# A change to a kernel

A Trainium2 kernel in raw Bass. Each change is traced through the code before it is run; then its result is given, and at the end why.

## The inputs

From the reference program:

~~~python
D_MODEL = 1024
BATCH = 1
SEQ = 256
DEPTH = 1
CHUNK = 64
Q_BLOCK = 2 * CHUNK
HEAD_DIM = 64
CONV_CH = 256
CONV_W = 3
SB_HEADS = 6
FOX_HEADS = 6
SB_DIM = SB_HEADS * HEAD_DIM
FOX_DIM = FOX_HEADS * HEAD_DIM
D_MIX = CONV_CH + SB_DIM + FOX_DIM
D_IN = 3 * CONV_CH + 3 * SB_DIM + 3 * FOX_DIM + FOX_HEADS
N_MOD = 6
N_EXPERTS = 32
TOP_K = 4
D_EXPERT = D_MODEL
SWIGLU_ALPHA = 1.702
SWIGLU_LIMIT = 7.0
EPS = 1e-6
DEPTH_2 = 2
CTX_LEN = 256
GRID_W = 64
NA_HEADS = 6
NA_WIN_ROWS = 8
NA_WIN_COLS = 16
GLA_HEADS = 4
GLA_DK = 32
GLA_DV = 64
GLA_RANK = 16
GLA_GATE_NORM = 16.0
GLA_CHUNK = 64
GQA_Q_HEADS = 6
GQA_KV_HEADS = 2
GQA_REP = GQA_Q_HEADS // GQA_KV_HEADS
Q_BLOCK_2 = 128
ROPE_THETA = 10000.0
ROPE_AXIS_PAIRS = HEAD_DIM // 4
FFN_HIDDEN = ((8 * D_MODEL + 3 * 256 - 1) // (3 * 256)) * 256
NA_W = NA_HEADS * HEAD_DIM
GLA_KW = GLA_HEADS * GLA_DK
GLA_VW = GLA_HEADS * GLA_DV
GQA_QW = GQA_Q_HEADS * HEAD_DIM
GQA_KVW = GQA_KV_HEADS * HEAD_DIM
LN_EPS = 1e-5
def setup_inputs(seed=0):
    out = dict(first_inputs(seed))
    for name, value in second_inputs(seed + 1).items():
        if name != "x":
            out[name + "_2"] = value
    return out
def setup_inputs(seed=0):
    import zlib
    import numpy as np
    out = dict(_drawn_inputs(seed))
    spreads = {}
    factors = {'sb_q_g': 5.863,
     'sb_k_g': 6.691,
     'fox_q_g': 6.221,
     'fox_k_g': 4.97,
     'router_b': 3.468,
     'b_mlp1': 8.0,
     'b_mlp2': 8.0,
     'ctx_2': 4.228,
     'b_ada_2': 5.556,
     'na_rpb_2': 64.0,
     'gla_wa2_2': 6.472,
     'gla_ba_2': 45.082,
     'gla_norm_w_2': 8.0,
     'gqa_qnorm_w_2': 8.0,
     'gqa_knorm_w_2': 8.0}
    for name, (base, spread) in spreads.items():
        noise = np.random.default_rng([zlib.crc32(name.encode()), seed]).standard_normal(out[name].shape)
        drawn = base * np.exp(spread * noise) if base else spread * noise
        out[name] = jnp.asarray(drawn.astype(out[name].dtype))
    for name, factor in factors.items():
        out[name] = (out[name] * factor).astype(out[name].dtype)
    return out
~~~

## The kernel

This version passes the check below. Parts that the changes do not touch are left out, as marked.

~~~python
from contextlib import ExitStack, contextmanager
import numpy as np
import concourse.bass as bass
from concourse import mybir
F32 = mybir.dt.float32
F32R = mybir.dt.float32r
U32 = mybir.dt.uint32
I32 = mybir.dt.int32
ALU = mybir.AluOpType
ACT = mybir.ActivationFunctionType
AX_X = mybir.AxisListType.X
P = 128
D = 1024
KC = D // P
S = 256
HD = 64
HEADS = 6
CONV = 256
EXPERTS = 32
TOPK = 4
HIDDEN = 2816
FC = HIDDEN // P
# ... lines 23 to 29 stand in the diff
EPS_RMS = 1e-6
EPS_LN = 1e-5
ALPHA = (2.0 * LAYERS) ** 0.25
NEG = -1e30
SWIGLU_LIMIT = 7.0
SWIGLU_ALPHA = 1.702
PARTS = 2
PIECES = ((0, 6), (6, 11))
SLOTS = 4
CW = 256
# ... lines 40 to 47 left out
def shape_tables():
    i = np.arange(P)
    f = np.float32
    t = {
# ... lines 52 to 55 left out
        "halves": (i[:, None] // 64 == i[None, :] // 64).astype(f),
        "headmask": ((i[:, None] // GDK == np.arange(GH)[None, :]) * GDK ** -0.5).astype(f),
        "headdiag": (i[:, None] // GDK == np.arange(GH * GDV)[None, :] // GDV).astype(f),
# ... lines 59 to 65 stand in the diff
    strict = i[None, :] < i[:, None]
    t["causal"] = np.concatenate([z, np.where(causal, 0, NEG)], 1).astype(f)
    t["strictneg"] = np.concatenate([z, np.where(strict, 0, NEG)], 1).astype(f)
    t["strict01"] = np.concatenate([z + 1, strict], 1).astype(f)
    c, k = i % 64, np.arange(64)
    lo = np.clip(c - 8, 0, 48)
# ... lines 72 to 92 left out
    return np.concatenate(list(t.values()), axis=1)
def pack(parts):
    at, where = 0, {}
# ... lines 96 to 98 left out
    return np.ascontiguousarray(np.concatenate(list(parts.values()), axis=1)), where
def feature_columns(v):
    return np.asarray(v).reshape(-1, P).T
def row(v):
    return np.tile(np.asarray(v).reshape(1, -1), (P, 1))
def packed_vectors(a):
    v = {
        "c": feature_columns(a["c"][0]),
        "cc": np.stack([feature_columns(a["c_2"][0]), feature_columns(a["c_ctx_2"])], 2).reshape(P, -1),
        "norm1_g": feature_columns(a["norm1_g"][0]),
        "norm2_g": feature_columns(a["norm2_g"][0]),
# ... lines 110 to 117 stand in the diff
        "f_b": row(a["fox_f_b"][0]),
        "sb_q_g": row(a["sb_q_g"][0]), "sb_k_g": row(a["sb_k_g"][0]),
# ... lines 120 to 140 left out
        self.sem, self.base, self.count = sem, 0, 0
    def one(self):
        self.count += 1
        return 1
    def at(self, n):
        return self.base + n
class Builder:
    def __init__(self, nc, dram, where):
        self.nc, self.dram, self.where = nc, dram, where
        self.ctx = ExitStack()
        self.counters = []
        self.names = {}
    def sb(self, name, shape, dt=F32, ctx=None):
        self.names[name] = self.names.get(name, 0) + 1
        if self.names[name] > 1:
            name += f"_{self.names[name]}"
        return (ctx or self.ctx).enter_context(self.nc.sbuf_tensor(name, shape, dt))
    def counter(self, name):
        s = Counter(self.ctx.enter_context(self.nc.semaphore(name)))
        self.counters.append(s)
        return s
# ... lines 162 to 167 left out
    def vec(self, name):
        at, n = self.where[name]
        return self.vecs[:, at:at + n]
    def tab(self, name):
        at, n = self.twhere[name]
        return self.tables[:, at:at + n]
    def allocate(self):
        nc = self.nc
        self.bank = [self.ctx.enter_context(nc.psum_tensor(f"bank{i}", [P, 512], F32)) for i in range(8)]
        self.ring = self.sb("ring", [P, SLOTS, KC, CW])
        self.landed = [self.ctx.enter_context(nc.semaphore(f"landed{i}")) for i in range(SLOTS)]
# ... lines 179 to 186 left out
        self.pe_ready = self.counter("pe_ready")
        self.dve_ready = self.counter("dve_ready")
# ... lines 189 to 197 left out
        self.turned = self.counter("turned")
# ... lines 199 to 202 left out
        self.gate_ready = self.counter("gate_ready")
# ... lines 204 to 209 left out
        self.tables = self.sb("tables", [P, self.dram["tables"].shape[1]])
# ... lines 211 to 217 left out
    def plan_chunks(self):
        d, plan, shape = self.dram, [], []
        def add(a, k0, kn, c0, width):
            half = (kn + 1) // 2
# ... lines 222 to 234 left out
        self.n_moe = len(plan)
# ... lines 236 to 258 left out
        self.next_use = 0
    def refill(self, sp, chunks):
        end = min(self.next_issue + chunks, self.issue_end)
        for n in range(self.next_issue, end):
            if n >= SLOTS:
                counter, value = self.free_at[n - SLOTS]
                sp.wait_ge(counter.sem, value)
            for (kk, cc), src in self.plan[n]:
                sp.dma_start(self.ring[:, n % SLOTS, kk, cc], src).then_inc(self.landed[n % SLOTS], 16)
        self.next_issue = end
    def plan_use(self, groups, whole=()):
        v, split, first = self.sums_ready.count, self.lo_ready.count, self.next_use
# ... lines 271 to 284 left out
        first = self.next_use
# ... lines 286 to 289 left out
        return dict(first=first, x0=x0, chunks=x1 - x0, bias=bias, nv=nv)
# ... lines 291 to 297 left out
    def side_step(self, pe, side, step):
        x, quarter = step // 4, step % 4
        nv, n = side["nv"], side["first"] + x
        w, landed = self.slot(n)
        cond = self.cond if nv == 1 else self.cond_pair
        if quarter == 0:
# ... lines 304 to 306 left out
            pe.wait_ge(self.landed[n % SLOTS], landed)
# ... lines 308 to 312 left out
    def side_last(self, pe, side):
        pe.wait_ge(self.rows_taken.sem, self.rows_taken.at(side["chunks"]))
        self.side_turn(side, side["chunks"] - 1).then_inc(self.rows_turned.sem, self.rows_turned.one())
    def side_copy(self, eng, copy, side, x):
        eng.wait_ge(self.rows_summed.sem, self.rows_summed.at(x + 1))
# ... lines 318 to 320 left out
        nv, c0, c1 = side["nv"], 2 * side["x0"], 2 * (side["x0"] + side["chunks"])
# ... lines 322 to 329 left out
    def split_buffers(self, name, depth, ctx):
        return [self.sb(f"{name}_{part}", [P, depth, KC, CW], F32R, ctx=ctx) for part in ("whi", "wlo")]
# ... lines 332 to 334 left out
        src, landed = self.slot(first + x)
# ... lines 336 to 343 left out
        src, _ = self.slot(first + x)
# ... lines 345 to 364 left out
        nv, c, pair = 1, self.cond[:, :, :], self.cond_pair[:, :, :]
        src, src_pair = (self.vec(x).rearrange("p (k v) -> p k v", k=KC) for x in ("c", "cc"))
# ... lines 367 to 408 left out
            def _(sp):
                self.refill(sp, chunks)
    def rms_modulate(self, gain, shift, scale):
        nc = self.nc
        total = self.bank[0][:, 0:S]
# ... lines 414 to 433 left out
            def _(pe):
                for k in range(KC):
                    pe.wait_ge(self.dve_ready.sem, self.dve_ready.at(k + 1))
                    mm = nc.tensor.matmul(total, self.tab("ones")[:, 0:P], self.h[:, k, S:2 * S],
                                          start=(k == 0), stop=(k == KC - 1))
                mm.then_inc(self.pe_ready.sem, self.pe_ready.one())
# ... lines 440 to 466 left out
        chunks = len(layout)
# ... lines 468 to 530 left out
            def _(dve):
                for i in nth:
                    self.split_low(dve, bufs, n, i, nth[i])
                    if i == 0:
                        self.input_low(dve, x, width)
            @block.sync
            def _(sp):
                self.refill(sp, chunks)
# ... lines 539 to 548 left out
                        mm = nc.tensor.transpose(self.bank[g % 8][0:rows, P * b:P * b + P], src, self.tab("ident"))
                    mm.then_inc(self.pe_ready.sem, self.pe_ready.one())
            @block.scalar
            def _(act):
                for g in range(0, len(jobs), 2):
                    sources, rows, dst = jobs[g]
                    act.wait_ge(self.pe_ready.sem, self.pe_ready.at(g + 1))
                    nc.scalar.copy(dst, self.bank[g % 8][0:rows, 0:P * len(sources)])\
                        .then_inc(self.act_ready.sem, self.act_ready.one())
            @block.vector
            def _(dve):
                for g in range(1, len(jobs), 2):
                    sources, rows, dst = jobs[g]
                    dve.wait_ge(self.pe_ready.sem, self.pe_ready.at(g + 1))
                    nc.vector.tensor_copy(dst, self.bank[g % 8][0:rows, 0:P * len(sources)])\
                        .then_inc(self.dve_ready.sem, self.dve_ready.one())
    def attention(self, units, name, side=None):
        nc = self.nc
        count = len(units)
        ident = self.tab("ident")
# ... lines 569 to 616 left out
                def _(sp):
                    self.refill(sp, side["chunks"])
# ... lines 619 to 721 left out
            def _(act):
                for i in range(4):
                    self.split_high(act, bufs, n, i)
                    if i == 0:
                        self.input_high(act, x, width)
# ... lines 727 to 745 left out
            def _(sp):
                self.refill(sp, 4)
# ... lines 748 to 787 left out
    def conv_and_gates(self, tok, conv, vpad, ctx):
# ... lines 789 to 794 left out
        side = self.plan_side(SIDES1["conv"], "b_ada", 1)
# ... lines 796 to 799 left out
        with self.stage() as block:
# ... lines 801 to 824 left out
            def _(sp):
                self.refill(sp, side["chunks"])
# ... lines 827 to 863 left out
            def _(dve):
# ... lines 865 to 873 left out
                for t in range(2):
                    for kind in range(2):
# ... lines 876 to 879 left out
                        nc.vector.reduce_sum(ms[:, t, kind, :], v, AX_X).then_inc(step.sem, step.one())
# ... lines 881 to 893 left out
                for t in range(2):
                    for kind in range(2):
# ... lines 896 to 900 left out
                        for q in range(2):
                            g = self.vec(("sb_" if kind == 0 else "fox_") + ("q_g" if q == 0 else "k_g"))
                            dst = v[:, 6 * q:6 * q + 6, :] if kind == 0 else fox[:, t, 6 * q:6 * q + 6, 0:HD]
# ... lines 904 to 937 left out
            def _(pe):
                for c in range(4):
                    pe.wait_ge(self.dve_ready.sem, self.dve_ready.at(c + 1))
                    nc.tensor.matmul(self.bank[c][:, :], self.tab("halves"),
                                                       sq[:, 2 * c:2 * c + 2, :], start=True, stop=True)\
                                                           .then_inc(self.pe_ready.sem, self.pe_ready.one())
# ... lines 944 to 952 left out
    def experts(self):
        with ExitStack() as ctx:
            comb = self.sb("moe_comb", [P, 2, EXPERTS], ctx=ctx)
            comb_t = self.sb("moe_comb_t", [EXPERTS, S], ctx=ctx)
# ... lines 957 to 965 stand in the diff
            self.mixture(comb_t, b2, ctx)
    def route(self, comb, comb_t, b2, ctx):
# ... lines 968 to 978 left out
        place_t = self.sb("rt_place_t", [EXPERTS, S], ctx=ctx)
        n_own = self.sb("rt_n_own", [EXPERTS, 1], ctx=ctx)
        after = self.sb("rt_after", [EXPERTS, 1], ctx=ctx)
# ... lines 982 to 993 stand in the diff
        side = self.plan_side((0, FRONT2), "b_ada0", 2)
        with self.stage() as block:
            @block.sync
            def _(sp):
                self.load(sp, b2[:, :], self.dram["b_mlp2"][0])
                self.refill(sp, side["chunks"])
                sp.wait_ge(self.loaded, self.n_loaded)
            @block.tensor
            def _(pe):
# ... lines 1003 to 1007 left out
                for x, (t, half) in enumerate(pieces):
# ... lines 1009 to 1011 left out
                    mm.then_inc(self.turned.sem, self.turned.one())
# ... lines 1013 to 1017 left out
                    mm = nc.tensor.transpose(self.bank[1][0:EXPERTS, P * t:P * t + P], comb[:, t, :], self.tab("ident"))
# ... lines 1019 to 1032 left out
                for t in range(2):
                    c = slice(P * t, P * t + P)
                    nc.tensor.matmul(tables[:, 0, t, 0:ITEMW], place_t[:, c], owns[:, :], start=True, stop=False)
# ... lines 1036 to 1061 stand in the diff
                        .then_inc(step.sem, step.one())
                dve.wait_ge(step.sem, step.count)
# ... lines 1064 to 1095 left out
                nc.vector.tensor_copy(comb_t[:, :], self.bank[1][0:EXPERTS, 0:S]).then_inc(step.sem, step.one())
                dve.wait_ge(self.pe_ready.sem, self.pe_ready.at(3))
                nc.vector.tensor_scalar(n_own[:, :], among[:, S - 1:S], 0.5, None, ALU.is_gt).then_inc(step.sem, step.one())
# ... lines 1099 to 1107 left out
                nc.vector.tensor_tensor(begin[:, :], ends, n_own[:, :], ALU.subtract).then_inc(step.sem, step.one())
                dve.wait_ge(step.sem, step.count)
                nc.vector.tensor_scalar(owns[:, :], items, begin[:, :], None, ALU.is_ge).then_inc(step.sem, step.one())
# ... lines 1111 to 1116 left out
                nc.vector.tensor_tensor(less[:, :], less[:, :], owns[:, :], ALU.mult)\
                    .then_inc(self.dve_ready.sem, self.dve_ready.one())
# ... lines 1119 to 1133 stand in the diff
                for x, (t, half) in enumerate(pieces):
                    act.wait_ge(self.turned.sem, self.turned.at(x + 1))
                    nc.scalar.copy(self.turned_h[:, t, 512 * half:512 * half + 512], self.bank[4 + x][:, :])\
# ... lines 1137 to 1141 left out
                e.then_inc(self.act_ready.sem, self.act_ready.one())
                for x in range(side["chunks"]):
# ... lines 1144 to 1353 stand in the diff
            def _(dve):
                for d in range(KC):
                    nc.vector.scalar_tensor_tensor(self.res[:, d, 0:S], acc(d), self.mod[:, 5, d, 0:1],
                                                   self.res[:, d, 0:S], ALU.mult, ALU.add)
            @block.sync
            def _(sp):
                self.refill(sp, SLOTS)
# ... lines 1361 to 1376 left out
    def layer_norm(self, width, gain, bias, l):
        nc = self.nc
        total, spread = self.bank[0][:, 0:width], self.bank[1][:, 0:width]
# ... lines 1380 to 1385 left out
                    mm = nc.tensor.matmul(total, self.tab("ones")[:, 0:P], self.res[:, k, 0:width],
                                          start=(k == 0), stop=(k == KC - 1))
# ... lines 1388 to 1390 left out
                    mm = nc.tensor.matmul(spread, self.tab("ones")[:, 0:P], self.h[:, k, 0:width],
                                          start=(k == 0), stop=(k == KC - 1))
# ... lines 1393 to 1425 left out
    def feed_forward(self, width, vectors):
        nc = self.nc
        fp = FC // PARTS
        with ExitStack() as ctx:
            hid = [self.sb(f"ff_hid_{part}", [P, fp, width], F32R, ctx=ctx) for part in ("hi", "lo")]
            sig = self.sb("ff_sig", [P, 2, width], ctx=ctx)
# ... lines 1432 to 1434 left out
            total = PARTS * (fp + outs)
            lows, highs = self.lo_ready.count, self.hi_ready.count
            n = self.plan_use([1] * total)
            for part in range(PARTS):
                at = part * (fp + outs)
                with self.stage() as block:
                    @block.tensor
                    def _(pe):
                        for f in range(fp):
# ... lines 1444 to 1446 left out
                            for side in range(2):
                                hi, lo = (b[:, (at + f) % 2, :, P * side:P * side + P] for b in bufs)
# ... lines 1449 to 1457 left out
                    def _(act):
# ... lines 1459 to 1461 left out
                        for f in range(fp):
# ... lines 1463 to 1466 left out
                            nc.scalar.activation(sig[:, f % 2, :], self.bank[2 * (f % 4)][:, 0:width], ACT.Sigmoid)\
                                .then_inc(self.gate_ready.sem, self.gate_ready.one())
                    @block.vector
                    def _(dve):
# ... lines 1471 to 1476 left out
                        for f in range(fp):
                            self.split_low(dve, bufs, n, at + f + 1, highs + at + f + 2 - self.hi_ready.base)
                            s = sig[:, f % 2, :]
                            dve.wait_ge(self.gate_ready.sem, self.gate_ready.at(f + 1))
# ... lines 1481 to 1486 left out
                            nc.vector.tensor_copy(hid[0][:, f, :], s).then_inc(step.sem, step.one())
# ... lines 1488 to 1491 left out
                    def _(sp):
                        self.refill(sp, fp)
# ... lines 1494 to 1509 left out
                    def _(act):
                        for m in range(at + 1, min(at + outs + 1, total)):
                            self.split_high(act, bufs, n, m)
# ... lines 1513 to 1526 left out
                    def _(sp):
                        self.refill(sp, outs)
# ... lines 1529 to 1532 left out
            def _(sp):
                self.load(sp, bias[:, :, :, :], self.dram["na_bias"][l])
                sp.wait_ge(self.loaded, self.n_loaded)
            @block.vector
            def _(dve):
                dve.wait_ge(self.loaded, self.n_loaded)
                mask = self.tab("colneg").unsqueeze(1).to_broadcast([P, HEADS * 4, 64])
                for t in range(2):
                    v = bias[:, t, :, :].rearrange("p h (r c) -> p (h r) c", c=64)
                    nc.vector.tensor_tensor(v, v, mask, ALU.add)
    def linear_and_norms(self, tok, vz, tiles, asking, l):
        nc = self.nc
        side = self.plan_side(SIDES[l]["norms"], f"b_ada{l}", 2)
# ... lines 1546 to 1561 left out
            def _(pe):
                for step in range(4 * side["chunks"]):
                    self.side_step(pe, side, step)
                self.side_last(pe, side)
            @block.sync
            def _(sp):
                self.refill(sp, side["chunks"])
# ... lines 1569 to 1655 left out
                def _(pool):
                    nc.gpsimd.memset(wa[:, :, :], 0.0).then_inc(self.pool_ready.sem, self.pool_ready.one())
                    nc.gpsimd.memset(cum[:, :, :, 0:1], 0.0).then_inc(self.pool_ready.sem, self.pool_ready.one())
                    pool.wait_ge(self.pool_ready.sem, self.pool_ready.at(2))
                @block.tensor
                def _(pe):
                    pe.wait_ge(self.loaded, self.n_loaded)
                    for e in range(2):
                        mm = nc.tensor.matmul(self.bank[e][:, :], wa[:, e, :], lr, start=True, stop=True)
                    mm.then_inc(self.pe_ready.sem, self.pe_ready.one())
# ... lines 1666 to 1696 left out
                            nc.vector.tensor_tensor_scan(cum[:, e, s, 1:S + 1], self.tab("ones"),
                                                                  gate[:, e, S * s:S * s + S], 0.0, ALU.mult, ALU.add)\
# ... lines 1699 to 1703 left out
                    def _(sp):
                        self.refill(sp, side["chunks"])
# ... lines 1706 to 1758 left out
        side = self.plan_side(SIDES[l][f"stream{s}"], f"b_ada{l}", 2)
# ... lines 1760 to 1869 left out
                def _(sp):
                    self.refill(sp, side["chunks"])
# ... lines 1872 to 1982 left out
            def _(sp):
                self.load(sp, self.dram["out"], self.res[:, :, 0:S])
                sp.wait_ge(self.loaded, self.n_loaded)
# ... lines 1986 to 2016 left out
~~~

## The check

Each version is built for the chip and then run in the instruction-level simulator with its race detector on. The run must end, and the outputs must be finite and agree with the reference within bounds. A version can fail by a data race, a semaphore race, a deadlock, NaN or inf, wrong values, a read of memory that it has not written, or a refusal by the build. The simulator fills memory that was never written with NaN and refuses most reads of bytes that still belong to an earlier tile.

## Change 1, to the kernel above

~~~diff
--- before.py
+++ after.py
@@ -23,7 +23,8 @@
 LAYERS = 2
 GH, GDK, GDV = 4, 32, 64
 KV_HEADS = 2
-PLACES = P
+PLACES = 64
+PAIR = 2 * PLACES
 ITEMS = EXPERTS + TOPK * S // PLACES
 ITEMW = ITEMS + ITEMS % 2 + 2
 LEVELS = (128, 64, 32, 16, 8, 4, 2, 1)
@@ -59,7 +60,8 @@
         "iota": np.tile(np.arange(ITEMW, dtype=f), (P, 1)),
         "places": np.tile(np.arange(1, PLACES + 1, dtype=f), (P, 1)),
         "line": i.astype(f)[:, None],
-        "line1": (i + 1).astype(f)[:, None],
+        "line4": np.tile(4 * i.astype(f)[:, None], (1, P)),
+        "quarter": np.repeat((i[:, None] - np.arange(4)[None, :]).astype(f), PLACES, axis=1),
     }
     z = np.zeros((P, P), f)
     causal = i[None, :] <= i[:, None]
@@ -110,8 +112,7 @@
         "out_norm_g": feature_columns(a["out_norm_g"][0]),
         "b_ada": feature_columns(a["b_ada"][0]),
         "conv_w": a["conv_w"][0].reshape(3, 2, P).transpose(2, 1, 0).reshape(P, 6),
-        "b_glu": a["b_mlp1"][0][:, ::2].reshape(EXPERTS * KC, P).T,
-        "b_lin": a["b_mlp1"][0][:, 1::2].reshape(EXPERTS * KC, P).T,
+        "b_mlp1": a["b_mlp1"][0].reshape(4 * EXPERTS, 512),
         "router_b": row(a["router_b"][0]),
         "router_w": a["router_w"][0].reshape(KC, P, EXPERTS).transpose(1, 0, 2).reshape(P, -1),
         "w_f": a["w_in"][0][:, 3072:3078].reshape(KC, P, 6).transpose(1, 0, 2).reshape(P, -1),
@@ -957,9 +958,9 @@
             b2 = self.sb("moe_b2", [EXPERTS, D], ctx=ctx)
             self.item_place = self.sb("moe_item_place", [P, 2, ITEMW], ctx=ctx)
             self.item_gate = self.sb("moe_item_gate", [P, 2, ITEMW], ctx=ctx)
+            self.item_row = self.sb("moe_item_row", [P, ITEMW], ctx=ctx)
             self.item_expert = self.sb("moe_item_expert", [1, ITEMW], I32, ctx=ctx)
-            self.n_items = self.sb("moe_n_items", [1, 1], I32, ctx=ctx)
-            self.put_back = self.sb("moe_put_back", [P, ITEMS, S], mybir.dt.bfloat16, ctx=ctx)
+            self.n_pairs = self.sb("moe_n_pairs", [1, 1], I32, ctx=ctx)
             self.turned_h = self.sb("moe_turned_h", [P, 2, D], ctx=ctx)
             with ExitStack() as inner:
                 self.route(comb, comb_t, b2, inner)
@@ -982,12 +983,14 @@
         begin = self.sb("rt_begin", [EXPERTS, 1], ctx=ctx)
         owns = self.sb("rt_owns", [EXPERTS, ITEMW], ctx=ctx)
         less = self.sb("rt_less", [EXPERTS, ITEMW], ctx=ctx)
+        pairs = self.sb("rt_pairs", [1, 1], ctx=ctx)
         raw = self.bank[0][:, 0:2 * EXPERTS].rearrange("p (t e) -> p t e", e=EXPERTS)
         rw = self.vec("router_w").rearrange("p (k e) -> p k e", e=EXPERTS)
         among = self.bank[2][0:EXPERTS, 0:S]
         ends = self.bank[2][0:EXPERTS, S:S + 1]
         tables = self.bank[3][:, 0:256].rearrange("p (a t i) -> p a t i", a=2, t=2)
-        ids, total = self.bank[3][0:1, 256:256 + ITEMW], self.bank[3][0:1, 320:321]
+        ids, used = self.bank[3][0:1, 256:256 + ITEMW], self.bank[3][0:1, 320:320 + ITEMW]
+        first_rows = self.bank[3][:, 384:384 + ITEMW]
         items = self.tab("iota")[0:EXPERTS, :]
         upto, ones = self.tab("upto"), self.tab("ones")
         pieces = [(t, half) for t in range(2) for half in range(2)]
@@ -1036,26 +1039,17 @@
                     nc.tensor.matmul(tables[:, 0, t, 0:ITEMW], ones[0:EXPERTS, 0:P], less[:, :], start=False, stop=True)
                     nc.tensor.matmul(tables[:, 1, t, 0:ITEMW], comb_t[:, c], owns[:, :], start=True, stop=True)
                 nc.tensor.matmul(ids, self.tab("line")[0:EXPERTS, :], owns[:, :], start=True, stop=True)
-                nc.tensor.matmul(total, n_own[:, :], ones[0:EXPERTS, 0:1], start=True, stop=True)\
+                nc.tensor.matmul(used, ones[0:EXPERTS, 0:1], owns[:, :], start=True, stop=True)
+                nc.tensor.matmul(first_rows, self.tab("line4")[0:EXPERTS, :], owns[:, :], start=True, stop=True)\
                     .then_inc(self.pe_ready.sem, self.pe_ready.one())
-                pe.wait_ge(self.dve_ready.sem, self.dve_ready.at(6))
-                for g in range(ITEMS // 2):
-                    if g >= 3:
-                        pe.wait_ge(self.dve_ready.sem, self.dve_ready.at(6 + g - 2))
-                    for i in (2 * g, 2 * g + 1):
-                        for t in range(2):
-                            c0 = S * (i % 2) + P * t
-                            mm = nc.tensor.matmul(self.bank[g % 3][:, c0:c0 + P],
-                                                  self.item_place[:, t, i:i + 1].to_broadcast([P, P]),
-                                                  self.tab("ident"), start=True, stop=True)
-                    mm.then_inc(self.pe_ready.sem, self.pe_ready.one())
-                    if 18 + g < 4 * side["chunks"]:
-                        self.side_step(pe, side, 18 + g)
+                for step in range(18, 4 * side["chunks"]):
+                    self.side_step(pe, side, step)
                 self.side_last(pe, side)
             @block.vector
             def _(dve):
                 step = self.dve_step
-                nc.vector.tensor_scalar(self.vec("b_lin"), self.vec("b_lin"), 1.0, None, ALU.add)
+                b_lin = self.vec("b_mlp1").rearrange("p (c two) -> p two c", two=2)[:, 1, :]
+                nc.vector.tensor_scalar(b_lin, b_lin, 1.0, None, ALU.add)
                 dve.wait_ge(self.pe_ready.sem, self.pe_ready.at(1))
                 nc.vector.tensor_tensor(
                     lg[:, :, :], raw, self.vec("router_b").unsqueeze(1).to_broadcast([P, 2, EXPERTS]), ALU.add)\
@@ -1119,15 +1113,12 @@
                 dve.wait_ge(self.pe_ready.sem, self.pe_ready.at(5))
                 nc.vector.tensor_copy(self.item_gate[:, :, :], tables[:, 1, :, 0:ITEMW])
                 nc.vector.tensor_copy(self.item_expert[:, :], ids)
-                nc.vector.tensor_copy(self.n_items[:, :], total)
-                nc.vector.tensor_copy(self.item_place[:, :, :], tables[:, 0, :, 0:ITEMW])\
-                    .then_inc(self.dve_ready.sem, self.dve_ready.one())
-                for g in range(ITEMS // 2):
-                    dve.wait_ge(self.pe_ready.sem, self.pe_ready.at(6 + g))
-                    nc.vector.tensor_scalar(self.put_back[:, 2 * g:2 * g + 2, :],
-                                            self.bank[g % 3][:, :].rearrange("p (i t) -> p i t", t=S),
-                                            self.tab("line1"), None, ALU.is_equal)\
-                                                .then_inc(self.dve_ready.sem, self.dve_ready.one())
+                nc.vector.tensor_copy(self.item_row[:, :], first_rows)
+                nc.vector.reduce_sum(pairs[:, :], used.rearrange("p (i two) -> p two i", two=2)[:, 0, :], AX_X)\
+                    .then_inc(step.sem, step.one())
+                nc.vector.tensor_copy(self.item_place[:, :, :], tables[:, 0, :, 0:ITEMW])
+                dve.wait_ge(step.sem, step.count)
+                nc.vector.tensor_copy(self.n_pairs[:, :], pairs[:, :])
                 self.side_bias(dve, side)
             @block.scalar
             def _(act):
@@ -1144,210 +1135,193 @@
                     self.side_copy(act, nc.scalar.copy, side, x)
     def mixture(self, comb_t, b2, ctx):
         nc = self.nc
-        per, n2 = 12, 4
-        assert per % SLOTS == 0 and n2 == SLOTS and self.n_moe % SLOTS == 0 and self.n_moe == self.next_use
-        w2hi, w2lo = self.split_buffers("moe", n2, ctx)
-        hid = [self.sb(f"moe_hid_{part}", [P, KC, PLACES], F32R, ctx=ctx) for part in ("hi", "lo")]
-        y = [self.sb(f"moe_y_{part}", [PLACES, n2, CW], F32R, ctx=ctx) for part in ("hi", "lo")]
-        back = self.sb("moe_back", [PLACES, S], F32R, ctx=ctx)
-        gate = self.sb("moe_gate", [PLACES, 2], ctx=ctx)
-        mark = self.sb("moe_mark", [P, 1], ctx=ctx)
-        x = self.h[:, :, 2 * P:3 * P]
-        glu, lin, sig = (self.h[:, 2 * m:2 * m + 2, 3 * P:4 * P] for m in range(3))
-        sel = self.h[:, 0:2, 0:PLACES]
+        assert self.n_moe % SLOTS == 0 and self.n_moe == self.next_use
+        slots, chunks, products = 12, 24, 9
+        more = self.sb("moe_ring", [P, slots - SLOTS, KC, CW], ctx=ctx)
+        piece = lambda j: (self.ring[:, j % slots, :, :] if j % slots < SLOTS else more[:, j % slots - SLOTS, :, :])\
+            .rearrange("p a b -> p (a b)").rearrange("p (k c) -> p k c", k=4)
+        x = self.sb("moe_x", [P, KC, PAIR], ctx=ctx)
+        hid = self.sb("moe_hid", [P, KC, PAIR], ctx=ctx)
+        glu, lin, sig, act_out = (self.sb(f"moe_{n}", [P, 2, 256], ctx=ctx) for n in ("glu", "lin", "sig", "act"))
+        y = self.sb("moe_y", [PAIR, D], ctx=ctx)
+        back = self.sb("moe_back", [PAIR, S], ctx=ctx)
+        sel = self.sb("moe_sel", [P, 2, PAIR], ctx=ctx)
+        gated = self.sb("moe_gated", [P, 2, PAIR], ctx=ctx)
+        row_of = self.sb("moe_row_of", [P, 4, PAIR], ctx=ctx)
+        ident, b1 = self.tab("ident"), self.vec("b_mlp1")
+        quarter_of = self.tab("quarter").rearrange("p (q c) -> p q c", q=4)
         acc = lambda d: self.bank[4 + d // 2][:, S * (d % 2):S * (d % 2) + S]
-        gates = self.bank[1][0:PLACES, 500:501]
-        sums, highs = self.counter("moe_sums"), self.counter("moe_highs")
-        dve_low, pool_low = self.counter("moe_dve_low"), self.counter("moe_pool_low")
-        glus, sigs, pairs = self.counter("moe_glus"), self.counter("moe_sigs"), self.counter("moe_pairs_read")
-        hidden, step = self.counter("moe_hidden"), self.counter("moe_dve_step")
-        y_high, y_low = self.counter("moe_y_high"), self.counter("moe_y_low")
-        sel_ready, back_ready = self.counter("moe_sel_ready"), self.counter("moe_back_ready")
-        gathered, x_ready = self.counter("moe_gathered"), self.counter("moe_x_ready")
-        next_gate, gate_ready = self.counter("moe_next_gate"), self.counter("moe_gate_ready")
-        gates_summed, put = self.counter("moe_gates_summed"), self.counter("moe_put")
-        landed = [self.counter(f"moe_landed{i}").sem for i in range(SLOTS)]
-        trips = lambda eng: eng.value_load(self.n_items[0:1, 0:1], min_val=1, max_val=ITEMS)
+        out = [self.bank[(0, 1, 3)[o % 3]] for o in range(6)]
+        misc = lambda half: self.bank[2][:, S * half:S * half + S]
+        halves_done = self.counter("moe_halves_done")
+        glus, lins, mults, sigs = (self.counter(f"moe_{n}") for n in ("glus", "lins", "mults", "sigs"))
+        hidden, turned, turned_taken = (self.counter(f"moe_{n}") for n in ("hidden", "turned_now", "turned_taken"))
+        y_taken, sel_ready, rows_ready = (self.counter(f"moe_{n}") for n in ("y_taken", "sel_ready", "rows_ready"))
+        landed = [self.counter(f"moe_landed{i}").sem for i in range(slots)]
+        trips = lambda eng: eng.value_load(self.n_pairs[0:1, 0:1], min_val=1, max_val=ITEMS // 2)
         expert_of = lambda eng, i: eng.value_load(self.item_expert[0:1, bass.ds(i, 1)], min_val=0, max_val=EXPERTS - 1)
-        def gather():
-            for k in range(KC):
-                for t in range(2):
-                    mm = nc.tensor.matmul(self.bank[2 + k // 4][:, PLACES * (k % 4):PLACES * (k % 4 + 1)],
-                                          self.turned_h[:, t, P * k:P * k + P], sel[:, t, :],
-                                          start=(t == 0), stop=(t == 1))
-            return mm
-        def gather_gates(i):
-            for t in range(2):
-                mm = nc.tensor.matmul(gates, sel[:, t, :], self.item_gate[:, t, bass.ds(i, 1)],
-                                      start=(t == 0), stop=(t == 1))
-            return mm
         with self.stage() as block:
             @block.tensor
             def _(pe):
                 n = trips(pe)
+                def gather(g, half):
+                    for k in (2 * g, 2 * g + 1):
+                        for t in range(2):
+                            mm = nc.tensor.matmul(misc(half)[:, PAIR * (k % 2):PAIR * (k % 2) + PAIR],
+                                                  self.turned_h[:, t, P * k:P * k + P], sel[:, t, :],
+                                                  start=(t == 0), stop=(t == 1))
+                    mm.then_inc(turned.sem, 1)
+                def free(i, at):
+                    pe.wait_ge(turned_taken.sem, i * products + (4 + at))
+                def turn_hidden(i, q, half):
+                    pe.wait_ge(hidden.sem, i * 4 + (q + 1))
+                    for j in range(2):
+                        mm = nc.tensor.transpose(misc(half)[:, PAIR * j:PAIR * j + PAIR],
+                                                 act_out[:, q % 2, P * j:P * j + P], ident)
+                    mm.then_inc(turned.sem, 1)
+                def pieces_of(i, o, lhs):
+                    for h in range(2):
+                        for m in range(2):
+                            j = 4 * o + 2 * h + m
+                            pe.wait_ge(landed[j % slots], i * 32 + 16 * (j // slots + 1))
+                        for k in range(4 * h, 4 * h + 4):
+                            if o >= 4 and k == 6:
+                                free(i, 9)
+                            for m in range(2):
+                                mm = nc.tensor.matmul(out[o][PLACES * m:PLACES * m + PLACES, :],
+                                                      lhs[:, k, PLACES * m:PLACES * m + PLACES],
+                                                      piece(4 * o + 2 * h + m)[:, k % 4, :],
+                                                      start=(o >= 4 and k == 0), stop=(k == KC - 1),
+                                                      skip_group_check=True)
+                        mm.then_inc(halves_done.sem, 1)
+                def first(i, q):
+                    nc.tensor.matmul(out[q][:, :], row_of[:, q, :], b1, start=True, stop=False, skip_group_check=True)
+                    pieces_of(i, q, x)
+                def put_back(half):
+                    for d in range(4 * half, 4 * half + 4):
+                        nc.tensor.matmul(acc(d), y[:, P * d:P * d + P], back[:, :], start=False, stop=False,
+                                         skip_group_check=True)
                 for d in range(KC):
                     mm = nc.tensor.matmul(acc(d), b2[:, P * d:P * d + P], comb_t[:, :], start=(d % 2 == 0), stop=False,
                                           skip_group_check=True)
-                mm.then_inc(put.sem, 1)
-                pe.wait_ge(sel_ready.sem, 2)
-                gather_gates(0).then_inc(gates_summed.sem, 1)
-                gather().then_inc(gathered.sem, 1)
-                pe.wait_ge(next_gate.sem, 1)
-                def put_back(i, c):
-                    pe.wait_ge(y_low.sem, i * n2 + (c + 1))
-                    for d in (2 * c, 2 * c + 1):
-                        for part in range(2):
-                            mm = nc.tensor.matmul(acc(d), y[part][:, c, P * (d % 2):P * (d % 2) + P], back[:, :],
-                                                  start=False, stop=False, skip_group_check=True)
-                    return mm
+                    if d < slots // 2:
+                        mm.then_inc(halves_done.sem, 1)
+                pe.wait_ge(sel_ready.sem, 1)
+                for g in range(4):
+                    if g >= 2:
+                        pe.wait_ge(turned_taken.sem, g - 1)
+                    gather(g, 1 - g % 2)
                 with pe.Fori(0, n) as i:
-                    pe.wait_ge(x_ready.sem, i * 2 + 2)
-                    for j in range(KC):
-                        pe.wait_ge(landed[j % SLOTS], i * 96 + 32 * (j // SLOTS + 1))
-                        if j >= 2:
-                            pe.wait_ge(pairs.sem, i * KC + (j - 1))
-                        w = self.ring[:, j % SLOTS, :, :].rearrange("p k (c two) -> p k two c", two=2)
-                        for half in range(2):
-                            for k in range(KC):
-                                mm = nc.tensor.matmul(self.bank[j % 2][:, S * half:S * half + PLACES],
-                                                      w[:, k, half, :], x[:, k, :], start=(k == 0), stop=(k == KC - 1))
-                        mm.then_inc(sums.sem, 1)
-                    pe.wait_ge(sel_ready.sem, i * 2 + 4)
-                    gather().then_inc(gathered.sem, 1)
-                    pe.wait_ge(back_ready.sem, i + 1)
-                    for c in range(n2):
-                        if c < 3:
-                            pe.wait_ge(dve_low.sem, i * 3 + (3 + c + 1))
-                        else:
-                            pe.wait_ge(pool_low.sem, i + 2)
-                        for k in range(KC):
-                            if c == 0:
-                                pe.wait_ge(hidden.sem, i * KC + (k + 1))
-                            if c == 1 and k == 0:
-                                gather_gates(i + 1)
-                            for term, (w, hp) in enumerate(((w2hi, hid[0]), (w2lo, hid[0]), (w2hi, hid[1]))):
-                                mm = nc.tensor.matmul(self.bank[c % 2][:, 0:CW], hp[:, k, :], w[:, c, k, :],
-                                                      start=(k == 0 and term == 0), stop=(k == KC - 1 and term == 2))
-                        mm.then_inc(sums.sem, 1)
-                        if c >= 1:
-                            put_back(i, c - 1)
-                    put_back(i, n2 - 1).then_inc(put.sem, 1)
+                    pe.wait_ge(rows_ready.sem, i + 1)
+                    free(i, 0)
+                    first(i, 0)
+                    first(i, 1)
+                    turn_hidden(i, 0, 0)
+                    first(i, 2)
+                    turn_hidden(i, 1, 1)
+                    first(i, 3)
+                    free(i, 1)
+                    turn_hidden(i, 2, 0)
+                    pe.wait_ge(sel_ready.sem, i + 2)
+                    for g in range(4):
+                        free(i, 2 + g)
+                        gather(g, 1 - g % 2)
+                    free(i, 6)
+                    for t in range(2):
+                        mm = nc.tensor.transpose(misc(1)[:, P * t:P * t + P], gated[:, t, :], ident)
+                    mm.then_inc(turned.sem, 1)
+                    free(i, 7)
+                    turn_hidden(i, 3, 0)
+                    pieces_of(i, 4, hid)
+                    pieces_of(i, 5, hid)
+                    pe.wait_ge(y_taken.sem, i * 2 + 1)
+                    put_back(0)
+                    pe.wait_ge(y_taken.sem, i * 2 + 2)
+                    put_back(1)
             @block.scalar
             def _(act):
                 n = trips(act)
-                def take_x(i):
-                    act.wait_ge(gathered.sem, i + 1)
-                    for half in range(2):
-                        nc.scalar.copy(x[:, 4 * half:4 * half + 4, :],
-                                       self.bank[2 + half][:, :].rearrange("p (k s) -> p k s", s=PLACES))\
-                                           .then_inc(x_ready.sem, 1)
-                def high(i, c):
-                    act.wait_ge(landed[c], i * 96 + 96)
-                    nc.scalar.copy(w2hi[:, c, :, :], self.ring[:, c, :, :]).then_inc(highs.sem, 1)
-                take_x(0)
+                def take(dst, half):
+                    nc.scalar.copy(dst, misc(half).rearrange("p (k c) -> p k c", k=2)).then_inc(turned_taken.sem, 1)
+                def sigmoid(i, q):
+                    act.wait_ge(glus.sem, i * 4 + (q + 1))
+                    nc.scalar.activation(sig[:, q % 2, :], glu[:, q % 2, :], ACT.Sigmoid, scale=SWIGLU_ALPHA)\
+                        .then_inc(sigs.sem, 1)
+                for g in range(4):
+                    act.wait_ge(turned.sem, g + 1)
+                    take(x[:, 2 * g:2 * g + 2, :], 1 - g % 2)
                 with act.Fori(0, n) as i:
-                    for p in range(KC):
-                        act.wait_ge(glus.sem, i * KC + (p + 1))
-                        nc.scalar.activation(sig[:, p % 2, :], glu[:, p % 2, :], ACT.Sigmoid, scale=SWIGLU_ALPHA)\
-                            .then_inc(sigs.sem, 1)
-                        if p >= 6:
-                            high(i, p - 6)
-                    high(i, 2)
-                    take_x(i + 1)
-                    high(i, 3)
-                    act.wait_ge(gate_ready.sem, i + 1)
-                    for c in range(n2):
-                        act.wait_ge(sums.sem, i * per + (KC + c + 1))
-                        nc.scalar.activation(y[0][:, c, :], self.bank[c % 2][:, 0:CW], ACT.Identity,
-                                             scale=gate[:, 0:1]).then_inc(y_high.sem, 1)
-            @block.gpsimd
-            def _(pool):
-                n = trips(pool)
-                nc.gpsimd.memset(mark[:, :], 0.0).then_inc(pool_low.sem, 1)
-                with pool.Fori(0, n) as i:
-                    pool.wait_ge(put.sem, i + 1)
-                    nc.gpsimd.tensor_copy(back[:, :],
-                                          self.put_back[0:PLACES, bass.ds(i, 1), :].rearrange("p i t -> p (i t)"))\
-                                              .then_inc(back_ready.sem, 1)
-                    pool.wait_ge(highs.sem, i * n2 + n2)
-                    nc.gpsimd.tensor_tensor(w2lo[:, 3, :, :], self.ring[:, 3, :, :], w2hi[:, 3, :, :].bitcast(F32),
-                                            ALU.subtract).then_inc(pool_low.sem, 1)
-                    pool.wait_ge(pool_low.sem, i + 2)
-                    pool.wait_ge(back_ready.sem, i + 1)
+                    sigmoid(i, 0)
+                    for q in range(3):
+                        sigmoid(i, q + 1)
+                        act.wait_ge(turned.sem, i * products + (4 + q + 1))
+                        take(hid[:, 2 * q:2 * q + 2, :], q % 2)
+                    for g in range(4):
+                        act.wait_ge(turned.sem, i * products + (4 + 3 + g + 1))
+                        take(x[:, 2 * g:2 * g + 2, :], 1 - g % 2)
+                    act.wait_ge(turned.sem, i * products + (4 + 8))
+                    take(back[:, :].rearrange("p (k c) -> p k c", k=2), 1)
+                    act.wait_ge(turned.sem, i * products + (4 + 9))
+                    take(hid[:, 6:8, :], 0)
+                    for c in range(2):
+                        act.wait_ge(halves_done.sem, i * 12 + (6 + 8 + 2 * c + 2))
+                        nc.scalar.copy(y[:, 512 * c:512 * c + 512], out[4 + c][:, :]).then_inc(y_taken.sem, 1)
             @block.vector
             def _(dve):
                 n = trips(dve)
-                def low(i, c):
-                    dve.wait_ge(highs.sem, i * n2 + (c + 1))
-                    nc.vector.tensor_tensor(w2lo[:, c, :, :], self.ring[:, c, :, :], w2hi[:, c, :, :].bitcast(F32),
-                                            ALU.subtract).then_inc(dve_low.sem, 1)
                 def select(i):
-                    for t in range(2):
-                        nc.vector.tensor_scalar(sel[:, t, :], self.tab("places"), self.item_place[:, t, bass.ds(i, 1)],
-                                                None, ALU.is_equal).then_inc(sel_ready.sem, 1)
-                for m in range(3):
-                    nc.vector.memset(lin[:, 0, m:m + 1], 0.0).then_inc(dve_low.sem, 1)
+                    for m in range(2):
+                        for t in range(2):
+                            mm = nc.vector.tensor_scalar(sel[:, t, PLACES * m:PLACES * m + PLACES], self.tab("places"),
+                                                         self.item_place[:, t, bass.ds(i * 2 + m, 1)], None,
+                                                         ALU.is_equal)
+                    mm.then_inc(sel_ready.sem, 1)
+                def select_gated(i):
+                    for m in range(2):
+                        for t in range(2):
+                            nc.vector.tensor_scalar(gated[:, t, PLACES * m:PLACES * m + PLACES], self.tab("places"),
+                                                    self.item_place[:, t, bass.ds(i * 2 + m, 1)],
+                                                    self.item_gate[:, t, bass.ds(i * 2 + m, 1)],
+                                                    ALU.is_equal, ALU.mult)
+                def bias_rows(i):
+                    for m in range(2):
+                        mm = nc.vector.tensor_scalar(row_of[:, :, PLACES * m:PLACES * m + PLACES], quarter_of,
+                                                     self.item_row[:, bass.ds(i * 2 + m, 1)], None, ALU.is_equal)
+                    mm.then_inc(rows_ready.sem, 1)
                 select(0)
-                dve.wait_ge(gates_summed.sem, 1)
-                nc.vector.tensor_copy(gate[:, 1:2], gates).then_inc(next_gate.sem, 1)
+                bias_rows(0)
                 with dve.Fori(0, n) as i:
-                    dve.wait_ge(next_gate.sem, i + 1)
-                    nc.vector.tensor_copy(gate[:, 0:1], gate[:, 1:2]).then_inc(gate_ready.sem, 1)
-                    dve.wait_ge(gathered.sem, i + 1)
-                    select(i + 1)
-                    e = expert_of(dve, i)
-                    for p in range(KC):
-                        g, l, s = glu[:, p % 2, :], lin[:, p % 2, :], sig[:, p % 2, :]
-                        bg = self.vec("b_glu")[:, bass.ds(e * KC + p, 1)]
-                        bl = self.vec("b_lin")[:, bass.ds(e * KC + p, 1)]
-                        pair = self.bank[p % 2]
-                        dve.wait_ge(sums.sem, i * per + (p + 1))
-                        nc.vector.tensor_scalar(g, pair[:, 0:PLACES], bg, SWIGLU_LIMIT, ALU.add, ALU.min)\
-                            .then_inc(glus.sem, 1)
-                        nc.vector.tensor_scalar(l, pair[:, S:S + PLACES], bl, SWIGLU_LIMIT + 1, ALU.add, ALU.min)\
-                            .then_inc(pairs.sem, 1)
-                        dve.wait_ge(pairs.sem, i * KC + (p + 1))
-                        nc.vector.scalar_tensor_tensor(l, l, 1 - SWIGLU_LIMIT, g, ALU.max, ALU.mult)\
-                            .then_inc(step.sem, 1)
-                        dve.wait_ge(step.sem, i * (3 * KC) + (3 * p + 1))
-                        dve.wait_ge(sigs.sem, i * KC + (p + 1))
-                        nc.vector.tensor_tensor(l, l, s, ALU.mult).then_inc(step.sem, 1)
-                        dve.wait_ge(step.sem, i * (3 * KC) + (3 * p + 2))
-                        nc.vector.tensor_copy(hid[0][:, p, :], l).then_inc(step.sem, 1)
-                        dve.wait_ge(step.sem, i * (3 * KC) + (3 * p + 3))
-                        nc.vector.tensor_tensor(hid[1][:, p, :], l, hid[0][:, p, :].bitcast(F32),
-                                                ALU.subtract).then_inc(hidden.sem, 1)
-                        if p == 6:
-                            low(i, 0)
-                    low(i, 1)
-                    low(i, 2)
-                    for c in range(n2):
-                        dve.wait_ge(y_high.sem, i * n2 + (c + 1))
-                        if c == 1:
-                            nc.vector.tensor_copy(gate[:, 1:2], gates).then_inc(next_gate.sem, 1)
-                        nc.vector.scalar_tensor_tensor(y[1][:, c, :], self.bank[c % 2][:, 0:CW], gate[:, 0:1],
-                                                       y[0][:, c, :].bitcast(F32), ALU.mult, ALU.subtract)\
-                                                           .then_inc(y_low.sem, 1)
-                    dve.wait_ge(y_low.sem, i * n2 + n2)
+                    for q in range(4):
+                        u = out[q][:, :].rearrange("p (c two) -> p two c", two=2)
+                        g, l, s = glu[:, q % 2, :], lin[:, q % 2, :], sig[:, q % 2, :]
+                        dve.wait_ge(halves_done.sem, i * 12 + (6 + 2 * q + 2))
+                        nc.vector.tensor_scalar(g, u[:, 0, :], SWIGLU_LIMIT, None, ALU.min).then_inc(glus.sem, 1)
+                        nc.vector.tensor_scalar(l, u[:, 1, :], SWIGLU_LIMIT + 1, 1 - SWIGLU_LIMIT, ALU.min, ALU.max)\
+                            .then_inc(lins.sem, 1)
+                        if q == 0:
+                            select_gated(i)
+                            select(i + 1)
+                        dve.wait_ge(lins.sem, i * 4 + (q + 1))
+                        nc.vector.tensor_tensor(l, l, g, ALU.mult).then_inc(mults.sem, 1)
+                        if q == 3:
+                            bias_rows(i + 1)
+                        dve.wait_ge(mults.sem, i * 4 + (q + 1))
+                        dve.wait_ge(sigs.sem, i * 4 + (q + 1))
+                        nc.vector.tensor_tensor(act_out[:, q % 2, :], l, s, ALU.mult).then_inc(hidden.sem, 1)
+                    dve.wait_ge(hidden.sem, i * 4 + 4)
             @block.sync
             def _(sp):
                 w1 = self.dram["w_mlp1"][0].rearrange("e (c p) n -> e p c n", p=P)
                 w2 = self.dram["w_mlp2"][0].rearrange("e (c p) n -> e p c n", p=P)
                 n = trips(sp)
                 with sp.Fori(0, n) as i:
-                    e = expert_of(sp, i)
-                    for j in range(per):
-                        if j < 3:
-                            sp.wait_ge(dve_low.sem, i * 3 + (j + 1))
-                        elif j == 3:
-                            sp.wait_ge(pool_low.sem, i + 1)
-                        else:
-                            sp.wait_ge(sums.sem, i * per + (j - 3))
-                        w, c = (w1, j) if j < KC else (w2, j - KC)
-                        for half in range(2):
-                            src = w[bass.ds(e, 1), :, 4 * half:4 * half + 4, c * CW:(c + 1) * CW]
-                            sp.dma_start(self.ring[:, j % SLOTS, 4 * half:4 * half + 4, :],
-                                         src.rearrange("e p c n -> (e p) c n")).then_inc(landed[j % SLOTS], 16)
+                    e = [expert_of(sp, i * 2 + m) for m in range(2)]
+                    for j in range(chunks):
+                        o, h, m = j // 4, j // 2 % 2, j % 2
+                        w, c = (w1, o) if o < 4 else (w2, o - 4)
+                        sp.wait_ge(halves_done.sem, i * 12 + (j // 2 + 1))
+                        src = w[bass.ds(e[m], 1), :, 4 * h:4 * h + 4, 512 * c:512 * c + 512]
+                        sp.dma_start(piece(j), src.rearrange("e p c n -> (e p) c n")).then_inc(landed[j % slots], 16)
         self.issue_end = len(self.plan)
         with self.stage() as block:
             @block.vector
~~~

### Trace

1. Hunks in order.
 - `PLACES = 64`, `PAIR = 128`. ITEMS = 32 + 1024/64 = 48, ITEMW = 50.
 - Tables: `line1` goes; `line4` [P,128] and `quarter` [P,256] come.
 - Vectors: `b_glu`, `b_lin` (256 + 256 columns) become `b_mlp1` (128 × 512).
 - `experts`: `item_row` and `n_pairs` come; `put_back` and `n_items` go.
 - `route`, names: bank 3 now also holds `used` (320:370) and `first_rows` (384:434), and `pairs` is new.
 - `route`, PE: the put-back matmuls go.
 - `route`, DVE: `item_row`, `pairs` and `n_pairs` are written.
 - `mixture`: rewritten with a 12-slot ring, pairs of items, outputs in banks 0, 1, 3, scratch `misc(0/1)` in the two halves of bank 2, and sums in banks 4 to 7.

2. Route tables. `tables` has 256/4 = 64 columns per entry and 50 are needed. The ids end at 306, `used` at 370 and `first_rows` at 434, all inside 512. Each `start=True` clears bits over the bank, not data, and every earlier group there is complete. `line4` gives 4e on all partitions, and `quarter` holds p − q, so `is_equal` selects p = 4e + q, the row of `b_mlp1` with columns 512q onward. These agree. Lines 1099 to 1107 and 1111 to 1116, which form `n_own` and `less`, are left out.

3. Is `n_pairs` ready and right? `reduce_sum` sums the even entries of `used`, which is the item count halved and rounded up. `dve.wait_ge(step.sem, step.count)` precedes the integer copy. An odd last item has no owner: expert 0, place 0, so its `sel` is zero. Its values are finite and gated by zero.

4. Removed waits in `route`: PE no longer waits for `dve_ready.at(6)`, so side steps from 18 on can run while DVE reads bank 3. The banks of `side_step` are in left-out lines, so nothing is concluded there.

5. Space. Old `mixture` buffers and `put_back`: 64 + 8 + 8 + 1 + 20 = 101 KiB. New: 64 + 4 + 4 + 8 + 4 + 1 + 1 + 1 + 2 = 89 KiB. The tables grow by 327 columns, 1308 bytes. Semaphores: 19 + 4 before, 11 + 12 now.

6. Ring. `halves_done` starts with 6 from the `b2` matmuls and gains 12 per trip. Piece j needs half j//2 − 6 finished, count 12i + j//2 + 1, which is the SP wait. Trip 0, j = 0 waits for 1; j = 12 waits for 7, the first real half; j = 23 waits for 12. Trip 1, j = 0 waits for 13, which covers the half holding piece 12. Each slot receives two DMAs a trip, and PE waits for 32i + 16 or 32i + 32. A slot never has two DMAs in flight. PE completes matmuls in program order, as the Trainium skill's TensorE page states, so an increment on the m = 1 matmul covers m = 0.

7. Output groups. For o < 4 the bias matmul with `start=True` writes 128 partitions and the rest accumulate. For o ≥ 4 the two `start` matmuls cover partitions 0–63 and 64–127, different quadrants of one bank. The Trainium skill's PSUM page confines the clearing to the written quadrants, so m = 1 does not clear m = 0.

8. Reuse of banks 0, 1 and 3. Output 3 takes bank 0 after `turn_hidden(i, 0, 0)` waited for `hidden`, which follows both DVE reads of output 0. Output 4 follows `turn_hidden` 1, and output 5 follows `turn_hidden` 2. The next trip's outputs 1 and 2 follow the `y_taken` waits. These are closed for the whole bank.

9. SBUF reuse. `act_out` for q = 2 follows `halves_done` of output 2, which PE reaches after transposing q = 0. `select(i + 1)` comes after the trip's first output, hence after the earlier gathers. `bias_rows(i + 1)` comes at q = 3, after the last bias matmul. The last trip, i = 23 at most, reads items 48 and 49 of 50 columns. All ordered.

10. Deadlock? ACT runs sigmoid 0, sigmoid 1, take q0, sigmoid 2, take q1, sigmoid 3, take q2, four x takes, `back`, last `hid`. PE runs outputs 0 and 1, turn 0, output 2, turn 1, output 3, turn 2, gathers, gated, turn 3. Nine products per trip match `products = 9`, with 4 initial. Each `free` asks for a take whose product was issued earlier: `free(i, 1)` needs only take q0. No cycle.

11. Bank 2. By columns, each half is freed before reuse: turn 2 follows `free(i, 1)`, and gather g follows `free(i, 2 + g)`. But does PE write one half while ACT reads the other? Before the loop, gather 0 writes half 1 and increments `turned`; gather 1 writes half 0 with no wait, since `if g >= 2` skips it. ACT meanwhile passes `act.wait_ge(turned.sem, 1)` and runs `nc.scalar.copy` from columns 256:512 of bank 2, all 128 partitions. PE's matmuls write columns 0:256 of bank 2, all 128 partitions. Nothing orders the two.

12. Does a later wait close it? Gather 2 waits only for `turned_taken` 1, so the take of gather 1 (half 0) is free to overlap gather 2 (half 1). In a trip, gather 1 waits `free(i, 3)`, the take of product 3, while product 4 (gather 0, half 1) may be under the ACT copy. Turn 1 also lacks a wait on take q0: it needs `hidden` q1, hence sigmoid 1, and ACT issues take q0 after that sigmoid. The overlap recurs in every trip.

13. Is that overlap allowed? The PSUM page says two engines on one bank and quadrant collide even at disjoint columns, and to guard by bank and quadrant, not by address. The two halves share the bank and all four quadrants. The old code guarded the bank: PE waited `next_gate` before writing columns 0:128 and 256:384 of bank 1 while DVE could read column 500, a wait that disjoint bytes would not need.

14. Weighing. Index arithmetic, semaphore counts, ring and operand shapes close. The fault is the unordered PE write and ACT read of bank 2, met at the initial gathers: ACT becomes ready to copy while PE goes straight on to gather 1, so the overlap is close to certain. What remains uncertain is whether the detector judges by bank or by bytes; by bytes the halves are clean and the version would pass. The forecast is a data race by PSUM bank conflict.

Verdict before the run: it fails with a data race (chance of passing: 38 in 100).

### Result

The version failed with a data race.

~~~text
PsumBankConflict: PSUM bank conflict (core 0): Activation READ(bank2) and the earlier PE WRITE(bank2) both use PSUM bank 2, partitions 0-31, and nothing orders them: the earlier instruction is PE instruction #1358 and engine Activation is only synchronized with PE instructions through #1354.
Prior Instruction I-3112 :  PE Matmult out=[dt.float32@bank2_set+128:[[512, 128], [1, 128]]] in=[dt.float32@moe_sel_set+128:[[256, 128], [1, 128]], dt.float32@moe_turned_h_set+1408:[[2048, 128], [1, 128]]] start_tensor_calc=False stop_tensor_calc=True tile_size=(128, 128) tile_position=(0, 0)  update:S[moe_turned_now]++1
Current Instruction I-3364 : ACT TensorCopy wait:S[moe_turned_now]>=1 out=[dt.float32@moe_x_set:[[1024, 128], [1, 256]]] in=[dt.float32@bank2_set+256:[[512, 128], [1, 256]]]  update:S[moe_turned_taken]++1
~~~

## Trying a fix

Steps 11 to 13. PE #1358, `moe_turned_h_set+1408`, is initial gather 1's last matmul (k = 3, t = 1), at `bank2_set+128`; Activation's `bank2_set+256` read knows PE only through #1354, gather 0. Each product needs its predecessor's take, in trips too; no bank is spare.

~~~diff
--- before.py
+++ after.py
@@ -1209,6 +1209,6 @@
                 pe.wait_ge(sel_ready.sem, 1)
                 for g in range(4):
-                    if g >= 2:
-                        pe.wait_ge(turned_taken.sem, g - 1)
+                    if g >= 1:
+                        pe.wait_ge(turned_taken.sem, g)
                     gather(g, 1 - g % 2)
                 with pe.Fori(0, n) as i:
@@ -1219,17 +1219,18 @@
                     turn_hidden(i, 0, 0)
                     first(i, 2)
+                    free(i, 1)
                     turn_hidden(i, 1, 1)
                     first(i, 3)
-                    free(i, 1)
+                    free(i, 2)
                     turn_hidden(i, 2, 0)
                     pe.wait_ge(sel_ready.sem, i + 2)
                     for g in range(4):
-                        free(i, 2 + g)
+                        free(i, 3 + g)
                         gather(g, 1 - g % 2)
-                    free(i, 6)
+                    free(i, 7)
                     for t in range(2):
                         mm = nc.tensor.transpose(misc(1)[:, P * t:P * t + P], gated[:, t, :], ident)
                     mm.then_inc(turned.sem, 1)
-                    free(i, 7)
+                    free(i, 8)
                     turn_hidden(i, 3, 0)
                     pieces_of(i, 4, hid)
~~~

Before product k of a trip PE now waits for 9i + 4 + k − 1 takes, so bank 2 is never written under an ACT copy. No cycle appears: take q0 needs only sigmoid 1, take q1 sigmoid 2 and take q2 sigmoid 3, whose outputs PE has already issued. No semaphore or buffer is added. The remaining risk is a fault in the rest of `mixture` or wrong values, which the first stop hid; the recounted waits and shapes close. Chance of passing: 82 in 100.

The patched version passed the check.

The patched version passed: the run bears out the order on bank 2 and shows no deadlock or wrong values; it was not run on a chip. The patch cures the fault and keeps the pairs of items. It gives up PE filling one half during ACT's copy of the other. The trips' waits were not tested apart from the initial one.

"no bank is spare" holds only of the banks as assigned: outputs alternating on banks 0 and 1 would stay ordered by `turn_hidden` and the `y_taken` waits, leaving bank 3. "take q0 needs only sigmoid 1" omits its wait on `turned`; turn 0 is issued before the new wait, so no cycle follows.

## Why change 1 failed

The deciding rule, from the Trainium skill's PSUM page, is bank and quadrant, not bytes. Before the change `gather` filled banks 2 and 3, ACT copied each whole, and PE waited for both copies through `x_ready` before gathering again.

A chip could be harmed too (not run) wherever the two accesses overlap in time: the page measures such pairs as raising `PSUM_COLLISION`, status 1004, with mostly wrong data for colliding readers.

The trace in hindsight. The forecast was right, by the right cause. Step 11 decided it, and step 13 supplied the bank and quadrant rule.

The recounts that hold: 101 and 89 KiB, 327 columns, 23 and 23 semaphores, nine products per trip, and `free(i, 3)` as the take of product 3.

The result settles the doubt in step 14 about whether the detector goes by bank or by bytes: by bank and partitions. The recurrences in step 12 follow from the code, but no run showed them: the failing one stopped at the first pair, and the patched version orders them all. Steps 2, 3 and 4 touch left-out lines; step 3's ownerless last item rests on how `owns` is finished there. The patched version's pass, with those parts unchanged, shows no fault in them.

To carry over. When a change double-buffers PSUM by column halves, check that accesses by two different engines to one bank and 32-partition quadrant are ordered, whichever halves they touch and even if both are reads, because the collision unit is the bank and quadrant; waits that protect each half's bytes alone do not suffice.
